# A change to a kernel

A Trainium2 kernel in raw Bass. Each change is traced through the code before it is run; then its result is given, and at the end why.

## The inputs

From the reference program:

~~~python
D_MODEL = 1024
BATCH = 1
SEQ = 2048
DEPTH = 1
DN_HEADS = 4
DN_HEAD_DIM = 128
DN_WIDTH = DN_HEADS * DN_HEAD_DIM
DN_CONV = 5
DN_CHUNK = 64
N_DIR = 2
SWA_Q_HEADS = 8
SWA_KV_HEADS = 2
SWA_HEAD_DIM = 64
SWA_WIDTH = SWA_Q_HEADS * SWA_HEAD_DIM
SWA_KV_WIDTH = SWA_KV_HEADS * SWA_HEAD_DIM
WINDOW = 128
BLOCK = 128
ROPE_THETA = 10000.0
EPS = 1e-6
MIX_WIDTH = DN_WIDTH + SWA_WIDTH
SPLITS = (DN_WIDTH, DN_WIDTH, DN_WIDTH, DN_WIDTH, N_DIR * DN_HEADS, N_DIR * DN_HEADS,
          SWA_WIDTH, SWA_KV_WIDTH, SWA_KV_WIDTH, SWA_WIDTH)
IN_WIDTH = 4 * DN_WIDTH + 2 * N_DIR * DN_HEADS + 2 * SWA_WIDTH + 2 * SWA_KV_WIDTH
CHUNK = 64
N_LEFT_CHUNKS = 8
BAND = (N_LEFT_CHUNKS + 1) * CHUNK
ATT_HEADS = 8
ATT_HEAD_DIM = 64
D_ATT = ATT_HEADS * ATT_HEAD_DIM
D_CONV = D_MODEL // 2
CONV_WIDTH = 3
MAX_REL = 128
N_REL = 2 * MAX_REL + 1
NEG_BIG = -1e30
IN_SIZES = (D_ATT, D_ATT, D_ATT, D_ATT, D_CONV, D_CONV, D_CONV, D_CONV, D_MODEL, D_MODEL)
IN_COLS = sum(IN_SIZES)
def setup_inputs(seed=0):
    out = dict(first_inputs(seed))
    for name, value in second_inputs(seed + 1).items():
        if name != "x":
            out[name + "_2"] = value
    return out
def setup_inputs(seed=0):
    import zlib
    import numpy as np
    out = dict(_drawn_inputs(seed))
    spreads = {}
    factors = {'norm_w': 3.812,
     'dn_out_norm_w': 19.309,
     'swa_q_norm_w': 8.0,
     'swa_k_norm_w': 8.0,
     'swa_sinks': 8.0,
     'rel_bias_2': 64.0,
     'conv_b_2': 64.0,
     'norm_g_2': 8.0,
     'w_att_out_2': 5.694}
    for name, (base, spread) in spreads.items():
        noise = np.random.default_rng([zlib.crc32(name.encode()), seed]).standard_normal(out[name].shape)
        drawn = base * np.exp(spread * noise) if base else spread * noise
        out[name] = __import__('jax').numpy.asarray(drawn.astype(out[name].dtype))
    for name, factor in factors.items():
        out[name] = (out[name] * factor).astype(out[name].dtype)
    return out
~~~

## The kernel

This version passes the check below. Parts that the changes do not touch are left out, as marked.

~~~python
from contextlib import ExitStack
import numpy as np
import concourse.bass as bass
from concourse import mybir
F32 = mybir.dt.float32
F32R = mybir.dt.float32r
BF16 = mybir.dt.bfloat16
I32 = mybir.dt.int32
ALU = mybir.AluOpType
ACT = mybir.ActivationFunctionType
AX_X = mybir.AxisListType.X
P = 128
SEQ = 2048
TILES = SEQ // P
# ... lines 15 to 17 left out
NCOL = 512
# ... lines 19 to 30 left out
HD = 64
# ... lines 32 to 35 left out
HUGE = 3e38
START = 1
# ... lines 38 to 40 left out
        self.nc, self.name, self.stack, self.used, self.last = nc, name, ExitStack(), [], last
# ... lines 42 to 54 left out
    def sb(self, name, shape, dt=F32):
        return self.stack.enter_context(self.nc.sbuf_tensor(f"{self.name}_{name}", shape, dt))
    def ps(self, name, shape):
        return self.stack.enter_context(self.nc.psum_tensor(f"{self.name}_{name}", shape, F32))
    def sem(self, name):
        self.used.append(self.nc.alloc_semaphore(f"{self.name}_{name}"))
        engines = (self.nc.gpsimd, self.nc.scalar, self.nc.vector, self.nc.tensor, self.nc.gpsimd)
        engines[len(self.used) % len(engines)].sem_inc(self.used[-1], START)
        return self.used[-1]
    def sems(self, name, n):
        return [self.sem(f"{name}{i}") for i in range(n)]
# ... lines 66 to 70 left out
        mm = nc.tensor.matmul(out, al, bh, start=False, stop=(last and i == n - 1))
    return mm
def keep_warm(nc, out, warm, n):
    for _ in range(n):
        nc.tensor.matmul(out, warm[:, 0:P], warm[:], start=True, stop=True)
# ... lines 76 to 86 left out
    raw = [c.sb(f"wraw{s}", [P, KT, P]) for s in range(2)]
    whi = [c.sb(f"whi{s}", [P, KT, P], F32R) for s in range(2)]
    wlo = [c.sb(f"wlo{s}", [P, KT, P], F32R) for s in range(2)]
# ... lines 90 to 93 left out
        mm = split_products(nc, out[:, at], [(whi[:, k, :], wlo[:, k, :], hi[:, k, at], lo[:, k, at])
                                             for k in range(KT)])
# ... lines 96 to 99 left out
    PAIRS = TILES // 2
    with Ctx(nc, "np", USED) as c:
        S = range(2)
        raw, whi, wlo = weight_tiles(c)
        wrow = c.sb("wrow", [P, DM])
        ident = c.sb("ident", [P, P])
# ... lines 106 to 121 left out
        turned = c.sems("turned", 2)
# ... lines 123 to 300 left out
            def turn(p):
                for e, t, s, at in rows_of(p):
                    pe.wait_ge(xs_ready[s], t // 4 + 1 + START)
                    pe.wait_ge(h_lo[e], p + START)
                    for k in range(KT):
                        part = slice(k * P, (k + 1) * P)
                        mm = nc.tensor.transpose(pt[e][:, part], xb[s][:, part], ident[:])
                    mm.then_inc(turned[e], 1)
# ... lines 309 to 348 left out
        S = range(2)
        raw = [c.sb(f"wraw{s}", [P, 2, WR]) for s in S]
        whi = c.sb("whi", [P, KT, WR], F32R)
        wlo = c.sb("wlo", [P, KT, WR], F32R)
        ob = [c.sb(f"ob{s}", [P, WR]) for s in S]
        ident = c.sb("ident", [P, P])
# ... lines 355 to 382 left out
        normed = c.sems("normed", 2)
# ... lines 384 to 611 left out
        whi = c.sb("whi", [P, KT, WIDTH], F32R)
        wlo = c.sb("wlo", [P, KT, WIDTH], F32R)
        ob = [c.sb(f"ob{s}", [P, WIDTH]) for s in range(2)]
        logits = c.sb("logits", [P, TILES, 2 * GATES])
        tri = c.sb("tri", [P, 3, P])
        bias = c.sb("bias", [P, GATES])
# ... lines 618 to 665 left out
            def store(t):
                sp.wait_ge(copied[t % 2], t // 2 + 1 + START)
                sp.dma_start(out[t], ob[t % 2][:]).then_inc(stored[t % 2], 16)
# ... lines 669 to 786 left out
def delta_scan(nc, consts, z_masks, t1_masks, pack, gates, o, warm):
# ... lines 788 to 795 left out
    with Ctx(nc, "ds", USED) as c:
        ident = c.sb("ident", [P, P])
# ... lines 798 to 803 left out
        gb = [[c.sb(f"gb{d}{b}", [P, GB, 4]) for b in B] for d in D]
# ... lines 805 to 811 left out
        t1 = [c.sb(f"t1{d}", [P, 4, HP]) for d in D]
# ... lines 813 to 819 left out
        ob = [c.sb(f"ob{d}", [P, W]) for d in D]
        state = [c.sb(f"state{d}", [P, 4, P]) for d in D]
        ps = [c.ps(f"ps{d}", [P, 4, W]) for d in D]
# ... lines 823 to 827 left out
        gate_in = [c.sems(f"gate_in{d}", 2) for d in D]
# ... lines 829 to 890 left out
            def load_gates(i, b, d):
                sp.dma_start(gb[d][b][:], gates[d, tile_of(d, i), :, 4 * GA:].rearrange(
                    "p (k h) -> p k h", h=4)).then_inc(gate_in[d][b], 16)
# ... lines 894 to 1000 left out
            def turn(k, b, n, d):
                dve.wait_ge(u_copied[d], k * NL + n + START)
                if d == 0:
                    ins = nc.vector.transpose(tt[d][:], u[d][b][:])
                else:
                    for g in B:
                        ins = nc.vector.transpose(tt[d][side(g, d)], u[d][b][at_half[g]])
                ins.then_inc(tt_done[d], 1)
# ... lines 1009 to 1035 left out
                def turns(n):
                    if more:
                        for d in D:
                            turn(i + 1, 1 - b, n, d)
# ... lines 1040 to 1209 left out
        def _(pe):
# ... lines 1211 to 1231 left out
            def level_u(k, n):
# ... lines 1233 to 1236 left out
                for h in range(4):
                    for d in D:
                        for g in B:
                            rows = side(g, d)
# ... lines 1241 to 1263 left out
            def last_x(k):
# ... lines 1265 to 1267 left out
                for h in range(4):
                    for d in D:
                        near, turned = at_half[d], side(d, d)
# ... lines 1271 to 1370 left out
def gates_rope(nc, raw, first_split, hi, lo, gate_out, consts, rows, norm_row, cos, sin, out, warm):
    NH = 10
    W = NH * HD
# ... lines 1374 to 1376 left out
    PAIRS = TILES // 2
    with Ctx(nc, "gr", USED) as c:
        S = range(2)
        whi = [first_split[0], c.sb("whi1", [P, KT, P], F32R)[:]]
        wlo = [first_split[1], c.sb("wlo1", [P, KT, P], F32R)[:]]
        ob = [c.sb(f"ob{s}", [P, NCOL]) for s in S]
        ident = c.sb("ident", [P, P])
# ... lines 1384 to 1389 left out
        st = [c.sb(f"st{s}", [P, 4, 2, NH]) for s in S]
# ... lines 1391 to 1414 left out
        scaled = c.sems("scaled", 2)
        turned = c.sems("turned", 2)
# ... lines 1417 to 1423 left out
        def _(sp):
# ... lines 1425 to 1438 left out
            def store(u):
                s = u % 2
                sp.wait_ge(copied[s], u // 2 + 1 + START)
                sp.dma_start(gate_out[u // 4, :, (u % 4) * NCOL:(u % 4 + 1) * NCOL], ob[s][:]).then_inc(stored[s], 16)
# ... lines 1443 to 1566 left out
        def _(act):
# ... lines 1568 to 1587 left out
            def copy_turned(t):
                s = t % 2
                act.wait_ge(turned[s], t // 2 + 1 + START)
                act.wait_ge(rope_stored, 16 * t + START)
                nc.scalar.copy(yt[:].rearrange("p a t -> p (a t)"), pt[s][:, 0:5 * P]).then_inc(turn_copied[s], 1)
                act.wait_ge(turn_copied[s], t // 2 + 1 + START)
                act.dma_start(out[t], yt[:]).then_inc(rope_stored, 16)
# ... lines 1595 to 1617 left out
        def _(pe):
            def unit(u):
# ... lines 1620 to 1625 left out
                split_products(nc, pp[s][:], [(whi[n % 2][:, k, :], wlo[n % 2][:, k, :], hi[:, k, at], lo[:, k, at])
                                              for k in range(KT)]).then_inc(product[s], 1)
            def turn(t):
                s = t % 2
                pe.wait_ge(scaled[s], t // 2 + 1 + START)
                pe.wait_ge(turn_copied[s], t // 2 + START)
                for a in range(5):
                    mm = nc.tensor.transpose(pt[s][:, a * P:(a + 1) * P], y[s][:, a, :], ident[:])
                mm.then_inc(turned[s], 1)
            keep_warm(nc, pp[0][:], warm, 4)
            for p in range(PAIRS):
                unit(2 * p)
                if p == 0:
                    pe.wait_ge(const_in, N_CONST + START)
                if p > 0:
                    turn(2 * p - 1)
# ... lines 1642 to 1648 stand in the diff
    first, end, ahead = span
    scale = float(HD) ** -0.5
# ... lines 1651 to 1656 stand in the diff
        sink = c.sb("sink", [P, 2, 8])
# ... lines 1658 to 1666 stand in the diff
        rd = [c.sb(f"rd{half}", [P, 2, P]) for half in S]
# ... lines 1668 to 1685 stand in the diff
        inverted = c.sems("inverted", 2)
        den_inv = c.sems("den_inv", 2)
        spread_done = c.sems("spread_done", 2)
        rd_copied = c.sems("rd_copied", 2)
        normed = c.sems("normed", 2)
        half_done = c.sems("half_done", 2)
        half_gated = c.sem("half_gated")
        if merge:
            merge_in = c.sem("merge_in")
            merge_w_in = c.sem("merge_w_in")
            merge_hi = c.sem("merge_hi")
            merge_lo = c.sem("merge_lo")
        gate_in = c.sems("gate_in", 2)
        stored = c.sems("stored", 2)
        bias_in = c.sems("bias_in", PAIRS)
        if later:
# ... lines 1702 to 1707 left out
            head_eps = c.sems("head_eps", 2)
            head_root = c.sem("head_root")
# ... lines 1710 to 1712 left out
        sinks = sink_rows is not None
        n_const = 1 + 2 * sinks
        bias_parts = 1 if sinks else PAIRS
        LD = load_tile.n_dma
        def wait(eng, sem, count):
            if count > 0:
                eng.wait_ge(sem, count + START)
        def span_of(t):
# ... lines 1721 to 1732 stand in the diff
            sp.dma_start(ident[:], consts[:, C_ID * P:(C_ID + 1) * P]).then_inc(const_in, 16)
            for part in range(bias_parts):
                load_bias(sp, bias, part).then_inc(bias_in[part], 16)
            if sinks:
                for a in range(2):
                    sp.dma_start(sink[:, a, :], sink_rows.to_broadcast([P, 8])).then_inc(const_in, 16)
            if later:
                w_out, delta_o, gate_rows, norm_row, ident_src = later.sources
                for s in S:
                    for d in range(2):
                        sp.dma_start(later.of[s][:, d, :], delta_o[d, s]).then_inc(delta_in[s], 16)
            with sp.Fori(1, TILES) as t:
                sp.wait_ge(tile_in, t * (LD * 16) + START)
                load_tile(sp, t, qr, kr, vr, tile_in)
            if merge:
                sp.dma_start(merge.raw[:, 0:4, :], merge.w_att[0]).then_inc(merge_w_in, 16)
                sp.dma_start(merge.raw[:, 4:8, :], merge.w_conv[0]).then_inc(merge_w_in, 16)
                sp.dma_start(merge.clo[:].bitcast(F32), merge.yconv.rearrange("m p t -> p m t")).then_inc(merge_in, 16)
                sp.wait_ge(merge_w_in, 32 + START)
                sp.wait_ge(merge_in, 16 + START)
            if later:
                sp.dma_start(later.raw[:], w_out).then_inc(raw_in, 16)
                sp.dma_start(later.wrow[:], norm_row.to_broadcast([P, P])).then_inc(row_const_in, 16)
                sp.dma_start(later.ident[:], ident_src[:, C_ID * P:(C_ID + 1) * P]).then_inc(row_const_in, 16)
                for s in S:
                    sp.dma_start(later.gate[s][:], gate_rows[s]).then_inc(row_const_in, 16)
# ... lines 1759 to 1762 left out
        if later:
            @block.gpsimd
            def _(pool):
                for s in S:
                    pool.wait_ge(delta_in[s], 32 + START)
                    of = later.of[s]
                    nc.gpsimd.tensor_tensor(of[:, 0, :], of[:, 0, :], of[:, 1, :], ALU.add).then_inc(both_summed[s], 1)
                    pool.wait_ge(both_summed[s], 1 + START)
# ... lines 1771 to 1849 stand in the diff
                        den_sum[half], 1)
                    dve.wait_ge(den_sum[half], t + 1 + START)
                nc.vector.reciprocal(den[s][:, 3, at], den[s][:, 0, at]).then_inc(inverted[half], 1)
                dve.wait_ge(inverted[half], t + 1 + START)
                wait(dve, spread_done[half], t)
                nc.vector.tensor_copy(rden[half][:].rearrange("p r (g d) -> p (r g) d", g=2),
                                      den[s][:, 3, at].unsqueeze(2).to_broadcast([P, 4, HD])).then_inc(den_inv[half], 1)
# ... lines 1857 to 1865 stand in the diff
                    dve.wait_ge(gate_in[s], 16 * u + 16 + START)
                    dve.wait_ge(half_done[half], t + 1 + START)
                    ins = nc.vector.tensor_tensor(ob[s][:, pair, :], ob[s][:, pair, :], gb[s][:, pair, :], ALU.mult)
                    ins.then_inc(normed[s] if half else half_gated, 1)
                elif half:
                    dve.wait_ge(half_done[half], t + 1 + START)
                    dve.sem_inc(normed[s], 1)
# ... lines 1873 to 1919 stand in the diff
                                     AX_X).then_inc(head_summed[s], 1)
                dve.wait_ge(head_summed[s], 1 + START)
                nc.vector.tensor_scalar(later.st[s][:, 1, :], later.st[s][:, 0, :], 1.0 / P, EPS, ALU.mult,
                                        ALU.add).then_inc(head_eps[s], 1)
            def round_off(i):
# ... lines 1925 to 1959 stand in the diff
                act.wait_ge(sink_diff[half], t + 1 + START)
                nc.scalar.activation(den[s][:, 2, at], den[s][:, 1, at], ACT.Exp).then_inc(sink_exp[half], 1)
# ... lines 1962 to 2015 stand in the diff
            return stack.enter_context(nc.sbuf_tensor(f"ahead_{name}", shape, dt))
        self.sources = w_out, delta_o, gate_rows, norm_row, consts
        self.raw = sb("raw", [P, KT, DM])
        self.whi = sb("whi", [P, KT, DM], F32R)
        self.wlo = sb("wlo", [P, KT, DM], F32R)
        self.of = [sb(f"of{s}", [P, 2, DN_W]) for s in range(2)]
        self.gate = [sb(f"gate{s}", [P, DN_W]) for s in range(2)]
        self.st = [sb(f"st{s}", [P, 4, 4]) for s in range(2)]
        self.wrow = sb("wrow", [P, P])
        self.ident = sb("ident", [P, P])
    PIECES = 16
    def piece(self, tile, i):
        half = slice((i % 2) * NCOL, (i % 2 + 1) * NCOL)
        return tile[:, i // 2, half]
def mix_output(nc, delta_o, sw_fm, gate_rows, gate_fm, ahead, x, out, warm):
    W = DN_W
    with Ctx(nc, "mo", USED) as c:
        S = range(2)
        ident, wrow, whi, wlo = ahead.ident, ahead.wrow, ahead.whi, ahead.wlo
        of, gate, st = ahead.of, ahead.gate, ahead.st
# ... lines 2036 to 2094 left out
        def _(dve):
            def rows(j, t):
# ... lines 2097 to 2175 left out
        def _(pe):
            def turn(j, t):
                i, s, u = of_pair(j, t)
                pe.wait_ge(m["gated"][s], u + 1 + START)
                pe.wait_ge(m["lo_ready"][s], u + START)
                for k in range(4):
                    mm = nc.tensor.transpose(pt[s][:, k * P:(k + 1) * P], mix[s][:, k * P:(k + 1) * P], ident[:])
                mm.then_inc(m["turned"][s], 1)
# ... lines 2184 to 2217 left out
def norm_combine(nc, name, x, norm_row, consts, chi, clo, later, w_first, w_raw, w_split, warm):
    PAIRS = TILES // 2
    with Ctx(nc, name, USED) as c:
        S = range(2)
# ... lines 2222 to 2224 left out
        ident = c.sb("ident", [P, P])
# ... lines 2226 to 2236 left out
        turned = c.sems("turned", 4)
# ... lines 2238 to 2256 left out
        def tile(n, e):
            return (TILES // 2) * (1 - n % 2) + 4 * e + n // 2
# ... lines 2259 to 2288 left out
        def _(act):
            def roots(n):
                q = n % 2
                for e in S:
# ... lines 2293 to 2295 left out
                    nc.scalar.activation(xs[s][:], xb[s][:], ACT.Square,
                                         accum_out=stat[q][:, 0, e:e + 1]).then_inc(sumsq[q], 1)
# ... lines 2298 to 2393 left out
STEPS = 7
# ... lines 2395 to 2401 left out
def project_second(nc, w_tiles, conv_w, consts, chi, clo, later, raw, w_split, qk, v_rows, z, yconv, sig, warm):
    KINDS = second_units()
    NU = len(KINDS)
# ... lines 2405 to 2419 left out
        S = range(2)
        t1 = c.sb("t1", [P, K4W, P])
        t2 = c.sb("t2", [P, K4W, P])
        whi = [w_split[0]] + [c.sb(f"whi{i}", [P, K4W, P], F32R)[:] for i in range(1, STEPS)]
        wlo = [w_split[1]] + [c.sb(f"wlo{i}", [P, K4W, P], F32R)[:] for i in range(1, STEPS)]
# ... lines 2425 to 2428 left out
        ob = [c.sb(f"ob{s}", [P, 2, NCOL]) for s in S]
# ... lines 2430 to 2433 left out
        ident = c.sb("ident", [P, P])
# ... lines 2435 to 2503 left out
            def store(b, u):
                R, j, what = UNITS[u]
                if what in PLAIN:
                    out, first = PLAIN[what]
                    m = 2 * (j - first) + COLS_OF[b]
                    at = slice(R * HALF + ROWS_OF[b] * NCOL, R * HALF + (ROWS_OF[b] + 1) * NCOL)
                    if what == "qk":
                        sp.wait_ge(added[b], u + 1 + START)
                    else:
                        sp.wait_ge(shaped[b], shapes(b, u) + 1 + START)
                    sp.dma_start(out[m, :, at], out_block(b)).then_inc(stored[b], 16)
# ... lines 2515 to 2819 left out
        def sb(name, shape, dt):
            return stack.enter_context(nc.sbuf_tensor(f"merge_{name}", shape, dt))
        self.yconv, self.w_att, self.w_conv = yconv, w_att, w_conv
        self.clo = sb("clo", [P, 4, SEQ], F32R)
        self.raw = sb("raw", [P, 8, P], F32)
        self.whi = sb("whi", [P, 8, P], F32R)
        self.wlo = sb("wlo", [P, 8, P], F32R)
class FinalAhead:
    def __init__(self, nc, stack, w_out):
        self.w_out = w_out
        self.raw = stack.enter_context(nc.sbuf_tensor("final_raw", [P, 3 * KT // 4, DM], F32))
def merge_branches(nc, att_fm, ahead, final, sig, out, warm):
    K4 = 4
    with Ctx(nc, "mb", USED) as c:
        S = range(2)
        G = range(GROUPS)
# ... lines 2836 to 2838 left out
        clo, raw, w_att, w_conv = ahead.clo, ahead.raw, ahead.w_att, ahead.w_conv
        whi = [ahead.whi, c.sb("whi1", [P, 2 * K4, P], F32R)]
        wlo = [ahead.wlo, c.sb("wlo1", [P, 2 * K4, P], F32R)]
# ... lines 2842 to 2995 left out
def final_output(nc, m_fm, ahead, x, norm_row, out, warm):
    with Ctx(nc, "fo", USED) as c:
        S = range(2)
        wrow = c.sb("wrow", [P, DM])
        raw3 = c.sb("raw3", [P, KT // 4, DM])
        whi = c.sb("whi", [P, KT, DM], F32R)
        wlo = c.sb("wlo", [P, KT, DM], F32R)
# ... lines 3003 to 3008 left out
        st = [c.sb(f"st{s}", [P, 4]) for s in S]
# ... lines 3010 to 3019 left out
        raw = [ahead.raw[:, at, :] for at in pieces[:3]] + [raw3[:]]
# ... lines 3021 to 3129 left out
def build(nc, d, out, scratch, stack, stage=lambda name: True):
    proj_fm = scratch("qkv_fm", [DN_TILES, P, SEQ])
    gate_rows = scratch("gate_rows", [TILES, P, 512])
    gate_fm = scratch("gate_fm", [4, P, SEQ])
# ... lines 3134 to 3139 left out
    warm = stack.enter_context(nc.sbuf_tensor("warm", [P, NCOL], BF16))
    if stage("dense1"):
        with nc.sbuf_tensor("h_hi", [P, KT, SEQ], F32R) as hi, nc.sbuf_tensor("h_lo", [P, KT, SEQ], F32R) as lo:
            norm_project(nc, d["x"], d["norm_w"], d["consts"], d["w_fm1"], d["conv1"], hi, lo, proj_fm, warm)
            with nc.sbuf_tensor("gate_raw", [P, KT, 512], F32) as gate_raw:
                rows_prepare(nc, d["w_rows1"], hi, lo, proj_rows, d["consts"], proj_fm, pack, warm, gate_raw[:],
                             d["w_gate1"][0])
                with nc.sbuf_tensor("gate_hi", [P, KT, P], F32R) as gate_hi, \
                        nc.sbuf_tensor("gate_lo", [P, KT, P], F32R) as gate_lo:
# ... lines 3149 to 3155 left out
    with ExitStack() as held:
        ahead = MixAhead(nc, held, d["w_out1"], delta_o, gate_rows, d["dn_norm"], d["consts"])
# ... lines 3158 to 3169 left out
    if stage("dense2"):
        with nc.sbuf_tensor("h2_hi", [P, N_COMB, 4, K4W, P], F32R) as chi, \
                nc.sbuf_tensor("h2_lo", [P, N_COMB, 4, K4W, P], F32R) as clo, \
                nc.sbuf_tensor("w2_raw", [P, 2, 2, K4W, P], F32) as w_raw, \
                nc.sbuf_tensor("w2_hi", [P, K4W, P], F32R) as w_hi, nc.sbuf_tensor("w2_lo", [P, K4W, P], F32R) as w_lo:
# ... lines 3175 to 3179 left out
    with ExitStack() as held:
        merge = MergeAhead(nc, held, yconv_fm, d["w_att2"], d["w_conv2"])
        if stage("ca"):
            chunk_attention(nc, d, qk_fm, v_rows, z_fm, att_fm, merge, warm)
        final = FinalAhead(nc, held, d["w_out2"])
        if stage("merge"):
            merge_branches(nc, att_fm, merge, final, sig_fm, m_fm, warm)
# ... lines 3187 to 3191 left out
def chunk_attention(nc, d, qk_fm, v_rows, z_fm, out, merge, warm):
    def load_tile(sp, t, qr, kr, vr, sem):
        at = bass.ds(t * P, P)
        sp.dma_start(qr[:, :, at], qk_fm[0:4, :, at].rearrange("m p t -> p m t")).then_inc(sem, 16)
        sp.dma_start(kr[:, :, at], qk_fm[4:8, :, at].rearrange("m p t -> p m t")).then_inc(sem, 16)
        sp.dma_start(vr[:, bass.ds(t, 1), :], v_rows[t].unsqueeze(1)).then_inc(sem, 16)
# ... lines 3198 to 3204 stand in the diff
        at = bass.ds(t * P, P)
        sp.dma_start(qr[:, :, at], rope_fm[t, :, 0:4, :]).then_inc(sem, 16)
        sp.dma_start(kr[:, :, at], rope_fm[t, :, 4:5, :]).then_inc(sem, 16)
        sp.dma_start(vr[:, bass.ds(t, 1), :], rows[t, :, SWV_AT:SWV_AT + P].unsqueeze(1)).then_inc(sem, 16)
# ... lines 3209 to 3215 stand in the diff
    w, w2 = a["w_in"][0], a["w_in_2"][0]
    nq = 3 * DN_W
    r = np.arange(P)
    low = r[:, None] <= r[None, :]
    big = np.float32(3e38)
    band = np.concatenate([np.where(r[None, :] >= r[:, None], 0, -big / 16), np.zeros((P, P)),
                           np.where(r[None, :] <= r[:, None], 0, -big / 16)], axis=1)
    consts = np.concatenate([np.eye(P), low, low.T, np.ones((P, P)), np.where(low, 0, -big),
# ... lines 3224 to 3232 left out
    inv_freq = np.float32(10000.0) ** (-np.arange(0, HD, 2, dtype=np.float32) / HD)
# ... lines 3234 to 3292 left out
~~~

## The check

Each version is built for the chip and then run in the instruction-level simulator with its race detector on. The run must end, and the outputs must be finite and agree with the reference within bounds. A version can fail by a data race, a semaphore race, a deadlock, NaN or inf, wrong values, a read of memory that it has not written, or a refusal by the build. The simulator fills memory that was never written with NaN and refuses most reads of bytes that still belong to an earlier tile. The race detector takes semaphore waits and drains, with what follows from them, as order. Queue order serves between TensorE's matmuls and transposes, except in the row-tile case below; on another engine it does not order a compute instruction's write after an earlier compute instruction's read, whatever the distance. It also counts as data races, when nothing orders them, two engines on one PSUM bank and 32-partition quadrant, reads included; two matmuls from different row tiles of one tiling mode into one bank and quadrant; and two Pool instructions in which different Q7 cores both read or both write the same 16 partitions, the cores being counted from each operand's start partition. A wait on an engine's compute instruction covers its earlier compute instructions. Most reads of SBUF or PSUM bytes last written under another tensor's name are refused, padding included.

## Change 1, to the kernel above

~~~diff
--- before.py
+++ after.py
@@ -1642,7 +1642,7 @@
                 unit(2 * p + 1)
                 turn(2 * p)
             turn(TILES - 1)
-def attention(nc, name, warm, n_warm, consts, load_tile, n_kt, bias_of, bias_shape, load_bias, sink_rows, lanes, shapes, span, out,
+def attention(nc, name, warm, n_warm, consts, load_tile, n_kt, bias_of, bias_shape, load_bias, sink_rows, lanes, shapes, span, deep, out,
               later=None, gate_fm=None, merge=None):
     key_tile, value_at = lanes
     nq, nk_tiles, vw = shapes
@@ -1651,6 +1651,11 @@
     S = range(2)
     G = range(2)
     PAIRS = 4
+    SLOTS = range(2 * deep)
+    GROUPS_OF = PAIRS // deep
+    NQ = TILES * GROUPS_OF
+    HALF_OF = 2 // deep
+    kp = n_kt * P
     with Ctx(nc, name, USED) as c:
         ident = c.sb("ident", [P, P])
         bias = c.sb("bias", bias_shape)
@@ -1658,9 +1663,9 @@
         qr = c.sb("qr", [P, nq, SEQ])
         kr = c.sb("kr", [P, nk_tiles, SEQ])
         vr = c.sb("vr", [P, TILES, vw])
-        neg = [c.sb(f"neg{g}", [P, n_kt * P]) for g in G]
-        pr = [[c.sb(f"pr{r}{g}", [P, n_kt * P]) for g in G] for r in S]
-        prt = [[c.sb(f"prt{r}{g}", [P, n_kt * P]) for g in G] for r in S]
+        neg = [c.sb(f"neg{k}", [P, kp]) for k in SLOTS]
+        pr = [[c.sb(f"pr{r}{k}", [P, kp]) for k in SLOTS] for r in S]
+        prt = [c.sb(f"prt{r}", [P, 2 * deep, kp]) for r in S]
         nmx = [c.sb(f"nmx{s}", [P, 8]) for s in S]
         den = [c.sb(f"den{s}", [P, 4, 8]) for s in S]
         rden = [c.sb(f"rden{half}", [P, 2, P]) for half in S]
@@ -1668,18 +1673,20 @@
         ob = [c.sb(f"ob{s}", [P, PAIRS, P]) for s in S]
         gb = [c.sb(f"gb{s}", [P, PAIRS, P]) for s in S] if gate_fm is not None else None
         bank = 512 if n_kt * P <= 512 else 1024
-        s_ps = [c.ps(f"s{g}", [P, bank]) for g in G]
-        t_ps = c.ps("t", [P, 1024])
-        o_ps = [c.ps(f"o{half}", [P, 4, P]) for half in S]
+        s_ps = [c.ps(f"s{k}", [P, bank]) for k in SLOTS]
+        t_ps = [c.ps(f"t{b}", [P, 4, P]) for b in range(3)]
+        o_ps = c.ps("o", [P, 4, P])
         const_in = c.sem("const_in")
         tile_in = c.sem("tile_in")
         scaled = c.sem("scaled")
-        scored = c.sems("scored", 2)
-        max_done = c.sems("max_done", 2)
-        exp_done = c.sems("exp_done", 2)
-        turned = c.sems("turned", 2)
-        pt_copied = c.sems("pt_copied", 2)
-        weighed = c.sems("weighed", 2)
+        scored = c.sems("scored", 2 * deep)
+        max_done = c.sems("max_done", 2 * deep)
+        exp_done = c.sems("exp_done", 2 * deep)
+        last_turned = c.sem("last_turned")
+        last_copied = c.sem("last_copied")
+        turned = c.sems("turned", 2 * deep)
+        pt_copied = c.sems("pt_copied", 2 * deep)
+        weighed = c.sems("weighed", 2 * deep)
         sink_diff = c.sems("sink_diff", 2)
         sink_exp = c.sems("sink_exp", 2)
         den_sum = c.sems("den_sum", 2)
@@ -1721,12 +1728,16 @@
             lo = max(0, t + ahead + 1 - n_kt)
             n = min(TILES, t + ahead + 1) - lo
             return t, t // 2, t % 2, lo, n, (n_kt - (t + ahead + 1 - lo)) * P
-        def program(tile, flush):
-            for t in range(TILES):
-                tile(span_of(t - 1) if t else None, span_of(t))
-            flush(span_of(TILES - 1))
-        def lagged(before, now, m, lag):
-            return (now, m - lag) if m >= lag else (before, m - lag + PAIRS)
+        def group(q):
+            return span_of(q // GROUPS_OF), deep * (q % GROUPS_OF)
+        def half_ending(q):
+            return (span_of(q // GROUPS_OF), (q % GROUPS_OF) // HALF_OF) if 0 <= q < NQ and (q + 1) % HALF_OF == 0 else None
+        def bank_of(q, k):
+            return k if deep == 1 else (2 * deep * q + k) % 3
+        def bank_before(q, k):
+            return (q - 1, k) if deep == 1 else divmod(2 * deep * q + k - 3, 2 * deep)
+        def last_tiles(q):
+            return max(0, q + 1 - GROUPS_OF * (4 - ahead)) if n_kt > 4 else 0
         @block.sync
         def _(sp):
             load_tile(sp, 0, qr, kr, vr, tile_in)
@@ -1771,79 +1782,81 @@
                     nc.gpsimd.tensor_tensor(of[:, 1, :], of[:, 0, :], of[:, 0, :], ALU.mult).then_inc(both_squared[s], 1)
         @block.tensor
         def _(pe):
-            keep_warm(nc, t_ps[:, 0:NCOL], warm, n_warm)
+            keep_warm(nc, t_ps[0][:].rearrange("p a q -> p (a q)"), warm, n_warm)
             pe.wait_ge(const_in, 16 * n_const + START)
-            def scores(now, m):
-                t, u, s, lo, n, b0 = now
-                M = PAIRS * t + m
-                if m == 0:
+            def scores(q):
+                (t, u, s, lo, n, b0), m0 = group(q)
+                if m0 == 0:
                     pe.wait_ge(tile_in, LD * 16 * min(TILES, t + ahead + 1) + START)
-                for g in G:
-                    wait(pe, max_done[g], M)
-                for a in range(0, n * P, 512):
-                    w = min(512, n * P - a)
+                for p in range(deep):
                     for g in G:
-                        rows = slice(HD * g, HD * g + HD)
-                        mm = nc.tensor.matmul(s_ps[g][:, a:a + w], qr[rows, m, t * P:(t + 1) * P],
-                                              kr[rows, key_tile(m), lo * P + a:lo * P + a + w], start=True, stop=True)
-                        if a + w == n * P:
-                            mm.then_inc(scored[g], 1)
-            def turn(now, m, g):
-                t, u, s, lo, n, b0 = now
-                M = PAIRS * t + m
-                pe.wait_ge(exp_done[g], M + 1 + START)
-                wait(pe, pt_copied[1 - g], M + g)
-                for a in range(n):
-                    mm = nc.tensor.transpose(t_ps[:, a * P:(a + 1) * P], pr[m % 2][g][:, a * P:(a + 1) * P], ident[:])
-                mm.then_inc(turned[g], 1)
-            def values(now, m):
-                t, u, s, lo, n, b0 = now
-                M = PAIRS * t + m
-                half = m // 2
-                for g in G:
-                    pe.wait_ge(pt_copied[g], M + 1 + START)
-                if m % 2 == 0:
-                    wait(pe, half_done[half], t)
-                for a in range(n):
+                        wait(pe, max_done[2 * p + g], q)
+                    m = m0 + p
+                    for a in range(0, n * P, 512):
+                        w = min(512, n * P - a)
+                        for g in G:
+                            rows = slice(HD * g, HD * g + HD)
+                            mm = nc.tensor.matmul(s_ps[2 * p + g][:, a:a + w], qr[rows, m, t * P:(t + 1) * P],
+                                                  kr[rows, key_tile(m), lo * P + a:lo * P + a + w], start=True, stop=True)
+                            if a + w == n * P:
+                                mm.then_inc(scored[2 * p + g], 1)
+            def turns(q):
+                (t, u, s, lo, n, b0), m0 = group(q)
+                for k in SLOTS:
+                    pe.wait_ge(exp_done[k], q + 1 + START)
+                    q1, k1 = bank_before(q, k)
+                    wait(pe, pt_copied[k1], q1 + 1)
+                    for a in range(min(n, 4)):
+                        mm = nc.tensor.transpose(t_ps[bank_of(q, k)][:, a, :], pr[q % 2][k][:, a * P:(a + 1) * P], ident[:])
+                    mm.then_inc(turned[k], 1)
+                if n > 4:
+                    wait(pe, last_copied, last_tiles(q) - 1)
+                    for k in SLOTS:
+                        mm = nc.tensor.transpose(t_ps[2][:, k, :], pr[q % 2][k][:, 4 * P:5 * P], ident[:])
+                    mm.then_inc(last_turned, 1)
+            def values(q):
+                (t, u, s, lo, n, b0), m0 = group(q)
+                half = m0 // 2
+                if half_ending(q):
+                    pe.wait_ge(rd_copied[half], t + 1 + START)
+                if m0 % 2 == 0:
+                    wait(pe, half_done[1 - half], t + half)
+                if n > 4:
+                    pe.wait_ge(last_copied, last_tiles(q) + START)
+                for p in range(deep):
                     for g in G:
-                        v0 = value_at(m, g)
-                        mm = nc.tensor.matmul(o_ps[half][HD * g:HD * g + HD, m % 2, :], vr[:, lo + a, v0:v0 + HD],
-                                              prt[m % 2][g][:, a * P:(a + 1) * P], start=(a == 0), stop=(a == n - 1))
-                        if a == n - 1:
-                            mm.then_inc(weighed[g], 1)
+                        pe.wait_ge(pt_copied[2 * p + g], q + 1 + START)
+                    for a in range(n):
+                        for g in G:
+                            k = 2 * p + g
+                            v0 = value_at(m0 + p, g)
+                            mm = nc.tensor.matmul(o_ps[HD * g:HD * g + HD, (m0 + p) % 2, :], vr[:, lo + a, v0:v0 + HD],
+                                                  prt[q % 2][:, k, a * P:(a + 1) * P], start=(a == 0), stop=(a == n - 1))
+                            if a == n - 1:
+                                mm.then_inc(weighed[k], 1)
             def spread(now, half):
                 t, u, s, lo, n, b0 = now
                 pe.wait_ge(den_inv[half], t + 1 + START)
+                wait(pe, half_done[1 - half], t + half)
                 for r in range(2):
-                    mm = nc.tensor.transpose(o_ps[half][:, 2 + r, :], rden[half][:, r, :], ident[:])
+                    mm = nc.tensor.transpose(o_ps[:, 2 + r, :], rden[half][:, r, :], ident[:])
                 mm.then_inc(spread_done[half], 1)
-            def behind(before, now, m):
-                t1, m1 = lagged(before, now, m, 1)
-                t2, m2 = lagged(before, now, m, 2)
-                if t1:
-                    turn(t1, m1, 0)
-                if t2:
-                    values(t2, m2)
-                if t1:
-                    turn(t1, m1, 1)
-                if t2 and m2 % 2:
-                    spread(t2, m2 // 2)
-            def tile(before, now):
-                for m in range(PAIRS):
-                    scores(now, m)
-                    behind(before, now, m)
-            def flush(last):
-                behind(last, None, 0)
-                values(last, PAIRS - 1)
-                spread(last, 1)
-            program(tile, flush)
+            for q in range(NQ + 2):
+                if q < NQ:
+                    scores(q)
+                if half_ending(q - 2):
+                    spread(*half_ending(q - 2))
+                if 1 <= q <= NQ:
+                    turns(q - 1)
+                if q >= 2:
+                    values(q - 2)
         @block.vector
         def _(dve):
             def denominators(now, half):
                 t, u, s, lo, n, b0 = now
                 at = slice(4 * half, 4 * half + 4)
-                for g in G:
-                    dve.wait_ge(exp_done[g], PAIRS * t + 2 * half + 2 + START)
+                for k in SLOTS:
+                    dve.wait_ge(exp_done[k], (GROUPS_OF * t + HALF_OF * (half + 1)) + START)
                 if sinks:
                     dve.wait_ge(sink_exp[half], t + 1 + START)
                     nc.vector.tensor_tensor(den[s][:, 0, at], den[s][:, 0, at], den[s][:, 2, at], ALU.add).then_inc(
@@ -1857,9 +1870,11 @@
             def finish(now, half):
                 t, u, s, lo, n, b0 = now
                 dve.wait_ge(rd_copied[half], t + 1 + START)
+                for k in SLOTS:
+                    dve.wait_ge(weighed[k], (GROUPS_OF * t + HALF_OF * (half + 1)) + START)
                 if half == 0:
                     wait(dve, stored[s], 16 * u)
-                nc.vector.tensor_tensor(ob[s][:, 2 * half:2 * half + 2, :], o_ps[half][:, 0:2, :], rd[half][:],
+                nc.vector.tensor_tensor(ob[s][:, 2 * half:2 * half + 2, :], o_ps[:, 0:2, :], rd[half][:],
                                         ALU.mult).then_inc(half_done[half], 1)
                 if gb is not None:
                     pair = slice(2 * half, 2 * half + 2)
@@ -1873,47 +1888,34 @@
             def sink_minus_max(now, half):
                 t, u, s, lo, n, b0 = now
                 at = slice(4 * half, 4 * half + 4)
-                for g in G:
-                    dve.wait_ge(max_done[g], PAIRS * t + 2 * half + 2 + START)
+                for k in SLOTS:
+                    dve.wait_ge(max_done[k], (GROUPS_OF * t + HALF_OF * (half + 1)) + START)
                 nc.vector.tensor_tensor(den[s][:, 1, at], nmx[s][:, at], sink[:, 0, at], ALU.add).then_inc(
                     sink_diff[half], 1)
-            def tile(before, now):
-                t, u, s, lo, n, b0 = now
-                for m in range(PAIRS):
-                    if before is None and not sinks:
-                        dve.wait_ge(bias_in[m], 16 + START)
-                        pair = slice(2 * m, 2 * m + 2)
-                        nc.vector.tensor_scalar(bias[:, pair, :], bias[:, pair, :], 1.0 / scale, None, ALU.mult).then_inc(
-                            scaled, 1)
-                        dve.wait_ge(scaled, m + 1 + START)
-                    for g in G:
-                        h = 2 * m + g
-                        M = PAIRS * t + m
-                        dve.wait_ge(scored[g], M + 1 + START)
-                        wait(dve, exp_done[g], M)
-                        nc.vector.tensor_tensor_reduce(neg[g][:, 0:n * P], s_ps[g][:, 0:n * P],
-                                                       bias_of(bias, h)[:, b0:b0 + n * P], -scale,
-                                                       sink[:, 1, h:h + 1] if sinks else HUGE, ALU.add, ALU.min,
-                                                       nmx[s][:, h:h + 1]).then_inc(max_done[g], 1)
-                        if h == 1 and before:
-                            finish(before, 0)
-                            denominators(before, 1)
-                        if h == 3 and sinks:
-                            sink_minus_max(now, 0)
-                        if h == 5:
-                            denominators(now, 0)
-                        if merge and t == 13 and h == 2:
-                            dve.wait_ge(merge_hi, 1 + START)
-                            nc.vector.tensor_tensor(merge.wlo[:], merge.raw[:], merge.whi[:].bitcast(F32),
-                                                    ALU.subtract).then_inc(merge_lo, 1)
-                        if h == 7 and before:
-                            finish(before, 1)
-                        if h == 7 and sinks:
-                            sink_minus_max(now, 1)
-                        if later and t in (2, 3) and h == 4:
-                            head_squares(t - 2)
-                        if later and t >= 8 and h in (2, 6):
-                            round_off(2 * (t - 8) + h // 4)
+            def scale_bias(m):
+                dve.wait_ge(bias_in[m], 16 + START)
+                pair = slice(2 * m, 2 * m + 2)
+                nc.vector.tensor_scalar(bias[:, pair, :], bias[:, pair, :], 1.0 / scale, None, ALU.mult).then_inc(
+                    scaled, 1)
+                dve.wait_ge(scaled, m + 1 + START)
+            def add_and_max(q, k):
+                (t, u, s, lo, n, b0), m0 = group(q)
+                h = 2 * m0 + k
+                dve.wait_ge(scored[k], q + 1 + START)
+                wait(dve, exp_done[k], q)
+                nc.vector.tensor_tensor_reduce(neg[k][:, 0:n * P], s_ps[k][:, 0:n * P],
+                                               bias_of(bias, h)[:, b0:b0 + n * P], -scale,
+                                               sink[:, 1, h:h + 1] if sinks else HUGE, ALU.add, ALU.min,
+                                               nmx[s][:, h:h + 1]).then_inc(max_done[k], 1)
+            def beside(t, h):
+                if merge and t == 13 and h == 2:
+                    dve.wait_ge(merge_hi, 1 + START)
+                    nc.vector.tensor_tensor(merge.wlo[:], merge.raw[:], merge.whi[:].bitcast(F32),
+                                            ALU.subtract).then_inc(merge_lo, 1)
+                if later and t in (2, 3) and h == 4:
+                    head_squares(t - 2)
+                if later and t >= 8 and h in (2, 6):
+                    round_off(2 * (t - 8) + h // 4)
             def head_squares(s):
                 dve.wait_ge(both_squared[s], 1 + START)
                 nc.vector.reduce_sum(later.st[s][:, 0, :], later.of[s][:, 1, :].rearrange("p (h d) -> p h d", h=4),
@@ -1925,35 +1927,50 @@
                 dve.wait_ge(raw_hi, i + 1 + START)
                 nc.vector.tensor_tensor(later.piece(later.wlo, i), later.piece(later.raw, i),
                                         later.piece(later.whi, i).bitcast(F32), ALU.subtract).then_inc(raw_lo, 1)
-            def flush(last):
-                finish(last, 0)
-                denominators(last, 1)
-                finish(last, 1)
             if sinks:
                 dve.wait_ge(const_in, 16 * n_const + START)
                 nc.vector.tensor_scalar(sink[:, 1, :], sink[:, 1, :], -1.0, None, ALU.mult).then_inc(scaled, 1)
                 dve.wait_ge(scaled, 1 + START)
                 dve.wait_ge(bias_in[0], 16 + START)
-            program(tile, flush)
+            for q in range(NQ + 3):
+                if q < GROUPS_OF and not sinks:
+                    scale_bias(q)
+                if half_ending(q - 3):
+                    finish(*half_ending(q - 3))
+                for k in SLOTS:
+                    if q < NQ:
+                        add_and_max(q, k)
+                    if k == 1 and half_ending(q - 1):
+                        denominators(*half_ending(q - 1))
+                    if q < NQ:
+                        beside(q // GROUPS_OF, 2 * deep * (q % GROUPS_OF) + k)
+                if sinks and half_ending(q):
+                    sink_minus_max(*half_ending(q))
         @block.scalar
         def _(act):
             act.wait_ge(const_in, 16 * n_const + START)
-            def exponent(now, m, g):
-                t, u, s, lo, n, b0 = now
-                M = PAIRS * t + m
-                h = 2 * m + g
-                act.wait_ge(max_done[g], M + 1 + START)
-                wait(act, turned[g], M - 1)
-                if h == 0:
-                    wait(act, normed[s], u)
-                nc.scalar.activation(pr[m % 2][g][:, 0:n * P], neg[g][:, 0:n * P], ACT.Exp, bias=nmx[s][:, h:h + 1],
-                                     scale=-1.0, accum_out=den[s][:, 0, h:h + 1]).then_inc(exp_done[g], 1)
-            def copy_turned(now, m, g):
-                t, u, s, lo, n, b0 = now
-                M = PAIRS * t + m
-                act.wait_ge(turned[g], M + 1 + START)
-                wait(act, weighed[g], M - 1)
-                nc.scalar.copy(prt[m % 2][g][:, 0:n * P], t_ps[:, 0:n * P]).then_inc(pt_copied[g], 1)
+            def exponent(q, k):
+                (t, u, s, lo, n, b0), m0 = group(q)
+                h = 2 * m0 + k
+                act.wait_ge(max_done[k], q + 1 + START)
+                wait(act, turned[k], q - 1)
+                wait(act, last_turned, last_tiles(q - 2))
+                if h % 4 == 0:
+                    wait(act, den_inv[h // 4], t - 1)
+                nc.scalar.activation(pr[q % 2][k][:, 0:n * P], neg[k][:, 0:n * P], ACT.Exp, bias=nmx[s][:, h:h + 1],
+                                     scale=-1.0, accum_out=den[s][:, 0, h:h + 1]).then_inc(exp_done[k], 1)
+            def copy_turned(q, k):
+                (t, u, s, lo, n, b0), m0 = group(q)
+                act.wait_ge(turned[k], q + 1 + START)
+                wait(act, weighed[k], q - 1)
+                w = min(n, 4)
+                nc.scalar.copy(prt[q % 2][:, k, 0:w * P].rearrange("p (a q) -> p a q", a=w),
+                               t_ps[bank_of(q, k)][:, 0:w, :]).then_inc(pt_copied[k], 1)
+            def copy_last(q):
+                act.wait_ge(last_turned, last_tiles(q) + START)
+                for k in SLOTS:
+                    wait(act, weighed[k], q - 1)
+                nc.scalar.copy(prt[q % 2][:, :, 4 * P:5 * P], t_ps[2][:, 0:2 * deep, :]).then_inc(last_copied, 1)
             def sink_exponent(now, half):
                 t, u, s, lo, n, b0 = now
                 at = slice(4 * half, 4 * half + 4)
@@ -1962,54 +1979,47 @@
             def copy_spread(now, half):
                 t, u, s, lo, n, b0 = now
                 act.wait_ge(spread_done[half], t + 1 + START)
-                nc.scalar.copy(rd[half][:], o_ps[half][:, 2:4, :]).then_inc(rd_copied[half], 1)
+                nc.scalar.copy(rd[half][:], o_ps[:, 2:4, :]).then_inc(rd_copied[half], 1)
             def store(now):
                 t, u, s, lo, n, b0 = now
                 act.wait_ge(normed[s], u + 1 + START)
                 act.dma_start(out[:, :, t * P:(t + 1) * P].rearrange("m p t -> p m t"), ob[s][:]).then_inc(
                     stored[s], 16)
-            def tile(before, now):
-                for m in range(PAIRS):
-                    which, mm = lagged(before, now, m, 1)
-                    if m == 0 and before:
-                        copy_spread(before, 0)
-                    if m == 2 and before:
-                        copy_spread(before, 1)
-                    for g in G:
-                        if which:
-                            copy_turned(which, mm, g)
-                        exponent(now, m, g)
-                        if m == 0 and g == 0 and gb is not None:
-                            t, u, s = now[0:3]
-                            act.dma_start(gb[s][:], gate_fm[:, :, t * P:(t + 1) * P].rearrange("m p t -> p m t")).then_inc(
-                                gate_in[s], 16)
-                        if m == 0 and g == 0 and sinks and before:
-                            sink_exponent(before, 1)
-                        if merge and now[0] == 12 and m == 2 and g == 1:
-                            act.wait_ge(merge_w_in, 32 + START)
-                            nc.scalar.copy(merge.whi[:], merge.raw[:]).then_inc(merge_hi, 1)
-                        if m == 2 and g == 0 and sinks:
-                            sink_exponent(now, 0)
-                    if m == 3 and before:
-                        store(before)
-                    if later and 7 <= now[0] < 15 and m in (1, 3):
-                        round_raw(2 * (now[0] - 7) + m // 2)
+            def load_gates(t):
+                s = t % 2
+                wait(act, normed[s], t // 2)
+                act.dma_start(gb[s][:], gate_fm[:, :, t * P:(t + 1) * P].rearrange("m p t -> p m t")).then_inc(gate_in[s], 16)
+            def beside(t, h):
+                if merge and t == 12 and h == 5:
+                    act.wait_ge(merge_w_in, 32 + START)
+                    nc.scalar.copy(merge.whi[:], merge.raw[:]).then_inc(merge_hi, 1)
+                if later and 7 <= t < 15 and h in (3, 7):
+                    round_raw(2 * (t - 7) + h // 4)
             def round_raw(i):
                 act.wait_ge(raw_in, 16 + START)
                 nc.scalar.copy(later.piece(later.whi, i), later.piece(later.raw, i)).then_inc(raw_hi, 1)
-            def flush(last):
-                copy_spread(last, 0)
-                for g in G:
-                    copy_turned(last, PAIRS - 1, g)
-                if sinks:
-                    sink_exponent(last, 1)
-                copy_spread(last, 1)
-                store(last)
-                if later:
-                    for s in S:
-                        act.wait_ge(head_eps[s], 1 + START)
-                        nc.scalar.activation(later.st[s][:, 2, :], later.st[s][:, 1, :], ACT.Sqrt).then_inc(head_root, 1)
-            program(tile, flush)
+            for q in range(NQ + 3):
+                if q < NQ and q % GROUPS_OF == 0 and gb is not None:
+                    load_gates(q // GROUPS_OF)
+                for k in SLOTS:
+                    if q < NQ:
+                        exponent(q, k)
+                    if k == 0 and half_ending(q - 2):
+                        copy_spread(*half_ending(q - 2))
+                    if 1 <= q <= NQ:
+                        copy_turned(q - 1, k)
+                    if q < NQ:
+                        beside(q // GROUPS_OF, 2 * deep * (q % GROUPS_OF) + k)
+                if 1 <= q <= NQ and last_tiles(q - 1) > last_tiles(q - 2):
+                    copy_last(q - 1)
+                if sinks and half_ending(q):
+                    sink_exponent(*half_ending(q))
+                if half_ending(q - 3) and half_ending(q - 3)[1]:
+                    store(half_ending(q - 3)[0])
+            if later:
+                for s in S:
+                    act.wait_ge(head_eps[s], 1 + START)
+                    nc.scalar.activation(later.st[s][:, 2, :], later.st[s][:, 1, :], ACT.Sqrt).then_inc(head_root, 1)
 class MixAhead:
     def __init__(self, nc, stack, w_out, delta_o, gate_rows, norm_row, consts):
         def sb(name, shape, dt=F32):
@@ -3198,7 +3208,7 @@
     load_tile.n_dma = 3
     attention(nc, "ca", warm, 8, d["consts"], load_tile, 5, lambda bias, h: bias[:, h, :], [P, 8, 5 * P],
               lambda sp, bias, m: sp.dma_start(bias[:, 2 * m:2 * m + 2, :], d["rel_bias"][:, 2 * m:2 * m + 2, :]), None,
-              (lambda m: m, lambda m, g: HD * (2 * m + g)), (4, 4, 512), (5, TILES - 1, 0), out,
+              (lambda m: m, lambda m, g: HD * (2 * m + g)), (4, 4, 512), (5, TILES - 1, 0), 1, out,
               gate_fm=z_fm, merge=merge)
 def window_attention(nc, d, rope_fm, rows, out, later, warm):
     def load_tile(sp, t, qr, kr, vr, sem):
@@ -3209,7 +3219,7 @@
     load_tile.n_dma = 3
     attention(nc, "wa", warm, 16, d["consts"], load_tile, 3, lambda bias, h: bias, [P, 3 * P],
               lambda sp, bias, m: sp.dma_start(bias[:], d["consts"][:, C_BAND * P:(C_BAND + 3) * P]), d["sinks"],
-              (lambda m: 0, lambda m, g: HD * g), (4, 1, P), (2, TILES - 2, 1), out,
+              (lambda m: 0, lambda m, g: HD * g), (4, 1, P), (2, TILES - 2, 1), 1, out,
               later)
 def host_layout(inputs):
     a = {k: np.asarray(v) for k, v in inputs.items()}
~~~

### Trace

1. Hunks in order.
- Signature gains `deep`; both callers pass 1, so `SLOTS` = 0..1, `GROUPS_OF` = 4, `NQ` = 64, `HALF_OF` = 2.
- `prt` becomes two tiles [P, 2, kp]; `t_ps` three one-bank tiles; `o_ps` one tile for both halves; new `last_turned`, `last_copied`.
- Helpers: `group(q)` gives t = q//4, m0 = q%4; `half_ending(q)` is set for odd q; `bank_of` = k; `bank_before` = (q-1, k); `last_tiles`.
- PE loop per q: scores(q), spread(q-2), turns(q-1), values(q-2).
- DVE: finish(q-3), add_and_max(q), denominators(q-1), sink_minus_max(q); `finish` waits `weighed`.
- ACT: exponent(q), copy_spread(q-2), copy_turned(q-1), copy_last(q-1), sink_exponent(q), store(q-3), `load_gates`. The `normed` wait in `exponent` becomes a `den_inv` wait.

2. PSUM space. ca: `bank` = 1024, so 2×2 + 3 + 1 = 8 banks. wa: 2 + 3 + 1 = 6. Both fit the 8 banks. `prt` holds the same bytes as before. Each transpose writes 128 fp32 inside one bank.

3. `last_tiles` in ca (ahead = 0): max(0, q+1-16). n = min(16, t+1) - max(0, t-4) first reaches 5 at t = 4, q = 16, where `last_tiles(16)` = 1. At q = 63 it is 48, the number of groups 16..63. `turns(17)` waits `last_copied` ≥ 1 before rewriting `t_ps[2]`, which is copy_last(16). `exponent(18)` waits `last_turned` ≥ `last_tiles(16)` = 1 before rewriting `pr[0]`. `values(16)` waits `last_copied` ≥ 1. In wa it is 0 and n ≤ 3, so the path is unused. The counts agree.

4. Can the loops deadlock? First trips, with sinks. PE0 scores(0); DVE0 maxima; ACT0 exponents. PE1 scores(1), turns(0) needing `exp_done` ≥ 1. DVE1 ends with sink_minus_max(0,0); ACT1 runs exponent(1,k), copy_turned(0,k), sink_exponent(0,0). PE2 scores(2), turns(1), values(0). DVE2 denominators(0,0) needs `exp_done` ≥ 2 and `sink_exp[0]` ≥ 1, both from ACT1. PE3 scores(3), spread(0,0) needing `den_inv[0]` ≥ 1 from DVE2, turns(2), values(1) needing `rd_copied[0]` ≥ 1. ACT3 issues copy_spread after exponent(3,0), which needs DVE3's max, which needs scores(3) only. DVE4 begins with finish(0,0), needing `weighed` ≥ 2 from PE3. PE4 values(2) waits `half_done[0]` ≥ 1 (`t + half` = 1), given by DVE4. ACT4 `load_gates(1)` waits `normed[1]` ≥ 0; ACT8 `load_gates(2)` waits `normed[0]` ≥ 1 from finish(0,1) in DVE6. Tail: PE65 spread(15,1), values(63); ACT65 copy_spread; DVE66 finish; ACT66 store. Every wait points at an earlier producer; no cycle.

5. The single `o_ps` bank, three engines. Group q = 2j writes slot 0, q = 2j+1 slot 1.
- values(2j) after finish of the previous half: `wait(pe, half_done[1 - half], t + half)`. For t = 1, half 0: `half_done[1]` ≥ 1, finish(0,1).
- spread has the same wait.
- copy_spread (ACT read) after `spread_done`. The Trainium skill, "PSUM — Partial Sum Buffer", states that matmuls complete in program order, so values(2j), issued one trip earlier, is covered. These use K = 128, a single row tile.
- values(2j+1) waits `rd_copied[half]` ≥ t+1, so the PE write follows the ACT read.
- finish waits `rd_copied` and `weighed[k]` ≥ 4t+2·half+2 = q+1.
- Between spread and values(2j+1), PE touches only `t_ps`.
No two engines overlap in this bank.

6. Do the written-bits survive? Groups g = 0 and 1 sit on partitions 0–63 and 64–127, different quadrants. Spread falls between the closed group of slot 0 and the `start=True` of slot 1; bits are cleared, data stays. Slot 0 remains readable by finish.

7. `t_ps[k]`, `prt`, `pr`, `neg`, `s_ps`. turns(q) waits `pt_copied[k]` ≥ q, the copy of q-1. copy_turned(q,k) waits `weighed[k]` ≥ q-1, values(q-2), the last reader of `prt[q%2][:, k]`. copy_last waits on both. exponent(q) waits `turned[k]` ≥ q-1 for `pr[q%2]`. add_and_max waits `exp_done[k]` ≥ q for `neg`. scores waits `max_done` ≥ q. values reads a < n: columns 0..511 from copy_turned, 512..639 from copy_last. `keep_warm` writes `t_ps[0]` on the PE queue ahead of the transposes. All these are closed.

8. `rd[half]`: copy_spread(t) rewrites what finish(t-1, half) read. For half 0, spread(t,0) waited `half_done[1]` ≥ t, a later DVE instruction than finish(t-1,0), which it covers. For half 1, spread waited `half_done[0]` ≥ t+1, again later. `rden` is guarded by `wait(dve, spread_done[half], t)`.

9. `den` row 0: exponent at h = 0, 4 waits `den_inv[h//4]` ≥ t-1, the copy of tile t-2, which follows the add and the reciprocal on DVE. Row 2: sink_exponent(t) follows that same ACT wait. Row 1: sink_minus_max(t) rewrites what sink_exponent(t-2) read; DVE waited `sink_exp` in denominators(t-2). `nmx[s]`: add_and_max rewrites after exp of t-2, covered by `exp_done`; the DVE read in sink_minus_max(t-2) reaches it through `sink_diff`, `sink_exp` and the wait in denominators(t-2).

10. `den` row 3: does reciprocal(t) rewrite what tensor_copy(t-2) read on the same engine without order? The copy increments `den_inv`; spread(t-2) waits on it; tensor_copy(t-1) waits `spread_done` ≥ t-1, which precedes reciprocal(t). The chain through exponent's `den_inv` wait and `exp_done` closes it as well.

11. `gb`, `ob`. `load_gates(t)` waits `normed[s]` ≥ u, finish(t-2,1), whose multiply is the last reader. `gate_in[s]`: one DMA in flight per semaphore, the next issued only after `normed`, which follows the wait 16u+16. `ob[s]`: finish half 0 waits `stored[s]` ≥ 16u; store(t-2) is issued in ACT trip 4(t-2)+6, finish(t,0) in DVE trip 4t+4. In wa `dve.sem_inc(normed[s], 1)` follows a wait on `half_done[1]`, covering the half 0 write.

12. `scale_bias(q)` for q < 4 precedes add_and_max(q), h = 2q, 2q+1, with the `scaled` wait. `beside`: ACT h = 5 at t = 12 matches old m = 2, g = 1; `round_raw` index 2(t-7)+h//4 spans 0..15; `round_off(i)` comes a tile later. Could `act.wait_ge(raw_in…)` stall? SP's loads depend only on `tile_in`, so no.

13. Semaphore counts: `weighed`, `turned`, `pt_copied` reach 64, each with one incrementing engine. `last_turned` and `last_copied` are never waited on in wa, since `last_tiles` is 0 there, which `wait` skips, and n ≤ 3 keeps the `n > 4` branches out. In ca `exponent` at q < 18 also skips. Two more semaphores per call are allocated; their release and the final SP waits lie in lines left out.

14. Weighing. No deadlock, no unordered access and no change of arithmetic was found; PSUM is exactly full in ca. The riskiest new access is the PE write of slot 1 into the shared `o_ps` bank beside the ACT read of slots 2–3, closed by `pe.wait_ge(rd_copied[half], t + 1 + START)`, with the DVE read closed by `wait(pe, half_done[1 - half], t + half)`. The forecast is a pass.

Verdict before the run: it passes the check (chance of passing: 82 in 100).

### Result

The version passed the check. It also gave the right result on a Trainium2 chip.

## Why change 1 passed

A near version failed with a semaphore race:

~~~text
SemaphoreRace: Activation (I-18083) increments semaphore 175:wa_pt_copied0 from 2 to 3 and is not ordered after PE (I-15523)'s wait for it >= 2, which can be met by Pool (I-15358) (incremented it to 1) and also by this update: on hardware the wait may pass after either.
~~~

From that version to this one:

~~~diff
--- before.py
+++ after.py
@@ -1734,7 +1734,7 @@
             return (span_of(q // GROUPS_OF), (q % GROUPS_OF) // HALF_OF) if 0 <= q < NQ and (q + 1) % HALF_OF == 0 else None
         def bank_of(q, k):
-            return k if n_kt > 4 else (2 * deep * q + k) % 3
+            return k if deep == 1 else (2 * deep * q + k) % 3
         def bank_before(q, k):
-            return (q - 1, k) if n_kt > 4 else divmod(2 * deep * q + k - 3, 2 * deep)
+            return (q - 1, k) if deep == 1 else divmod(2 * deep * q + k - 3, 2 * deep)
         def last_tiles(q):
             return max(0, q + 1 - GROUPS_OF * (4 - ahead)) if n_kt > 4 else 0
~~~

The exposed place is `wait(pe, pt_copied[k1], q1 + 1)` in `turns`. With `deep == 1`, `bank_before` gives `(q - 1, k)`. So turns(1), k = 0, waits `pt_copied[0]` ≥ 1 + START = 2 before its transposes. Their `turned[0]` releases copy_turned(1,0), the increment from 2 to 3, so the wait is ordered ahead of that increment. The same wait ≥ 2 in values(0) stands in both versions; here the `turns` wait before it has already been met.

In the near version wa (`n_kt` = 3) took `divmod(2 * deep * q + k - 3, 2 * deep)`. For q = 1, k = 0 that is (-1, 1): count 0, so `wait` skips. PE's first wait ≥ 2 on `wa_pt_copied0` came at k = 1, from (0, 0), after the k = 0 transposes; this is likely I-15523. Nothing then held the second copy, I-18083, behind it.

The rule comes from the message: an increment that could also meet a wait must be ordered after that wait or after the increments that the wait counted. Pool's I-15358 is the `sem_inc(self.used[-1], START)` in `sem`. Any two of the three increments include an ACT copy, so harm on a chip looks unlikely (not run).

The trace in hindsight. Step 7 holds the deciding line, "turns(q) waits `pt_copied[k]` ≥ q", but tested it only as protection of `t_ps[k]`, not as the order between a wait and the next increment. Step 14 ranked the `o_ps` bank as riskiest; the near version broke elsewhere. Step 4 is false in "which needs scores(3) only": by `wait(dve, exp_done[k], q)` that maximum also waits for exponent(2,0), which comes a trip earlier, so the absence of a cycle stands.

Step 13 is false in "reach 64, each with one incrementing engine". `sem` adds START from a rotating engine, Pool for `wa_pt_copied0` by the message, so that semaphore has two incrementers and the counts end at 64 + 1 = 65. That error hid the semaphore risk.

Step 13 left semaphore release and the final SP waits to left-out lines; the pass settles that doubt for the check.

To carry over. When a change alters which slot's semaphore a producer waits on before reusing a bank, and the semaphores get a START increment from another engine, run the first trips and check that the next increment is ordered after the first wait for each count or after the increments that this wait counted, skipped zero-count waits included.
